# A change to a kernel

A Trainium2 kernel in Tile. Each change is traced through the code before it is run; then its result is given, and at the end why.

## The inputs

From the reference program:

~~~python
D_MODEL = 1024
BATCH = 1
SEQ = 1024
DEPTH = 1
A_WIDTH = 256
A_GROUPS = 4
A_GDIM = A_WIDTH // A_GROUPS
CHUNK = 128
B_WIDTH = 256
POOL_WINDOWS = (2, 4, 8, 16)
B_GROUPS = len(POOL_WINDOWS)
B_GDIM = B_WIDTH // B_GROUPS
C_HEADS = 4
C_HEAD_DIM = 64
C_VDIM = 2 * C_HEAD_DIM
C_QK_WIDTH = C_HEADS * 2 * C_HEAD_DIM
C_V_WIDTH = C_HEADS * C_VDIM
Q_BLOCK = 128
N_BUCKETS = 32
MAX_EXACT = 16
MAX_DISTANCE = 128
IN_COLS = 2 * A_WIDTH + B_WIDTH + 2 * C_QK_WIDTH + C_V_WIDTH
N_BRANCH = 3
D_FF = 2816
CONV_WIDTH = 3
EPS = 1e-6
kernel_name = 'hybrid_gated_parallel_block'
_drawn_inputs = setup_inputs
def setup_inputs(seed: int = 0) -> dict:
    key = jax.random.key(seed)
    ks = jax.random.split(key, 24)
    L, D = DEPTH, D_MODEL
    def nrm(k, shape, scale):
        return jax.random.normal(k, shape, jnp.float32) * scale
    def gain(k, shape):
        return 1.0 + nrm(k, shape, 0.05)
    return {
        'x': nrm(ks[0], (BATCH, SEQ, D), 1.0),
        'attn_norm_g': gain(ks[1], (L, D)),
        'w_in': nrm(ks[2], (L, D, IN_COLS), D ** -0.5),
        'w_gate': nrm(ks[3], (L, D, N_BRANCH * D), D ** -0.5),
        'b_gate': nrm(ks[4], (L, N_BRANCH * D), 0.01),
        'sgu_ln_g': gain(ks[5], (L, A_WIDTH)),
        'sgu_ln_b': nrm(ks[6], (L, A_WIDTH), 0.01),
        'sgu_w': nrm(ks[7], (L, A_GROUPS, CHUNK, CHUNK), CHUNK ** -0.5),
        'sgu_b': gain(ks[8], (L, A_GROUPS, CHUNK)),
        'proj_a': nrm(ks[9], (L, A_WIDTH, D), A_WIDTH ** -0.5),
        'pool_w': nrm(ks[10], (L, B_GROUPS, B_GDIM, B_GDIM), B_GDIM ** -0.5),
        'pool_scale': gain(ks[11], (L, B_WIDTH)),
        'proj_b': nrm(ks[12], (L, B_WIDTH, D), B_WIDTH ** -0.5),
        'diff_lam': nrm(ks[13], (L, 4, C_HEAD_DIM), 0.1),
        'diff_subln_g': gain(ks[14], (L, C_VDIM)),
        'proj_c': nrm(ks[15], (L, C_V_WIDTH, D), C_V_WIDTH ** -0.5),
        'w_out': nrm(ks[16], (L, D, D), D ** -0.5),
        'ffn_norm_g': gain(ks[17], (L, D)),
        'w_up': nrm(ks[18], (L, D, 2 * D_FF), D ** -0.5),
        'conv_w': nrm(ks[19], (L, CONV_WIDTH, D_FF), CONV_WIDTH ** -0.5),
        'conv_b': nrm(ks[20], (L, D_FF), 0.01),
        'w_down': nrm(ks[21], (L, D_FF, D), D_FF ** -0.5),
        'rel_bias': nrm(ks[22], (N_BUCKETS, C_HEADS), 0.5),
        'final_norm_g': gain(ks[23], (D,)),
    }
def setup_inputs(seed=0):
    import zlib
    import numpy as np
    out = dict(_drawn_inputs(seed))
    spreads = {}
    factors = {'b_gate': 8.0,
     'sgu_ln_g': 4.987,
     'sgu_ln_b': 59.285,
     'sgu_b': 3.891,
     'pool_scale': 2.778,
     'diff_lam': 8.0,
     'diff_subln_g': 2.968,
     'conv_b': 24.651,
     'ffn_norm_g': 3.481}
    for name, (base, spread) in spreads.items():
        noise = np.random.default_rng([zlib.crc32(name.encode()), seed]).standard_normal(out[name].shape)
        drawn = base * np.exp(spread * noise) if base else spread * noise
        out[name] = jnp.asarray(drawn.astype(out[name].dtype))
    for name, factor in factors.items():
        out[name] = (out[name] * factor).astype(out[name].dtype)
    return out
~~~

## The kernel

This version passes the check below. Parts that the changes do not touch are left out, as marked.

~~~python
import math
from contextlib import ExitStack
import numpy as np
import concourse.bass as bass
import concourse.tile as tile
from concourse import mybir
from concourse.masks import make_identity
from concourse._compat import with_exitstack
F32 = mybir.dt.float32
I32 = mybir.dt.int32
F32R = mybir.dt.float32r
AF = mybir.ActivationFunctionType
ALU = mybir.AluOpType
AX = mybir.AxisListType
P = 128
D = 1024
S = 1024
KT = D // P
NH = 512
DFF = 2816
FT = DFF // P
NHEAD = 4
NREL = 1151
PASSES = ((0, 0), (0, 1), (1, 0))
C_GA, C_GF, C_GO = 0, 8, 16
C_BG = 24
C_CB = C_BG + 24
C_CW = C_CB + FT
C_PS = C_CW + 3 * FT
C_SG = C_PS + 2
C_IW = C_SG + 1
C_CI = C_IW + 2
C_END = C_CI + 32
W_LG, W_LB = 0, 256
W_BS = 512
W_LAM = W_BS + 256
W_END = W_LAM + 256
@with_exitstack
def trunk_kernel(
# ... lines 40 to 50 left out
    w_qk: bass.AP,
    w_gate: bass.AP,
    w_proj: bass.AP,
    w_out: bass.AP,
# ... lines 55 to 57 left out
):
    nc = tc.nc
    PSUM = bass.MemoryType.PSUM
    const = ctx.enter_context(tc.tile_pool(name="const", bufs=1))
    sm = ctx.enter_context(tc.tile_pool(name="sm", bufs=2))
    cp = ctx.enter_context(tc.tile_pool(name="cp", bufs=6))
    wp = ctx.enter_context(tc.tile_pool(name="wp", bufs=13))
    ap_ = ctx.enter_context(tc.tile_pool(name="ap", bufs=34))
    dram = ctx.enter_context(tc.tile_pool(name="dram", bufs=1, space=bass.MemoryType.DRAM))
    cnt = [0]
    def nm(s):
        cnt[0] += 1
        return f"{s}_{cnt[0]}"
    def a4(shape=None, dt=F32, n="a"):
        return ap_.tile(shape or [P, S], dt, tag="a", name=nm(n))
    def w4(shape=None, dt=F32, n="w"):
        return wp.tile(shape or [P, S], dt, tag="w", name=nm(n))
    def c2(n="c", dt=F32):
        return cp.tile([P, NH], dt, tag="c", name=nm(n))
    def tiny(n, tag, bufs=4):
        return sm.tile([P, n], F32, tag=tag, name=nm(tag), bufs=bufs)
    def split(hi, lo, src, eng=None):
        nc.scalar.copy(hi, src)
        (eng or nc.vector).tensor_tensor(out=lo, in0=src, in1=hi.bitcast(F32), op=ALU.subtract)
    def half(j):
        return slice(j * NH, (j + 1) * NH)
    def accumulate(dst, src):
        nc.gpsimd.dma_start(out=dst, in_=src, accum_op=ALU.add)
    cs = const.tile([P, C_END], F32, name="cs")
    nc.sync.dma_start(out=cs, in_=cpk)
    ident = const.tile([P, P], F32, name="ident")
    make_identity(nc, ident)
    ones = const.tile([P, P], F32, name="ones")
    nc.vector.memset(ones, 1.0)
    RB = const.tile([P, S], F32, name="RB")
    def col(c):
        return cs[:, c:c + 1]
# ... lines 95 to 102 left out
        for _ in range(1 if act else 3):
# ... lines 104 to 107 left out
    def ss_cols(ps, sq, nt, nk, k):
        for t in range(nt):
            c = t * nk + k
            nc.tensor.matmul(ps[:, c:c + 1], lhsT=sq[:, t * P:(t + 1) * P], rhs=ones[:, 0:1],
                             start=True, stop=True)
    def bcast_rows(rs, nt, dst, pool):
        for g in range(0, nt, 4):
            pb = pool()
            for j in range(4):
                nc.tensor.matmul(pb[:, j * P:(j + 1) * P], lhsT=rs[:, g + j:g + j + 1].broadcast_to([P, P]),
                                 rhs=ident, start=True, stop=True)
            nc.scalar.copy(dst[:, g * P:(g + 4) * P], pb)
    def rms4(sq, hs, pool):
        rms4b(rms4a(sq, pool), hs, pool)
    def rms4a(sq, pool):
        ps = pool()
        ss_cols(ps, sq, 4, 1, 0)
        t = tiny(4, "ssum")
        nc.vector.tensor_scalar(out=t, in0=ps[:, :4], scalar1=1.0 / D, scalar2=1e-6, op0=ALU.mult, op1=ALU.add)
        return rsqrt(t, 4)
    def rms4b(r, hs, pool):
        bcast_rows(r, 4, RB[:, hs], pool)
    def add_sq(acc, blk, alloc):
        if acc is None:
            acc = alloc()
            nc.scalar.activation(out=acc, in_=blk, func=AF.Square)
            return acc
        sq = c2("sq")
        nc.scalar.activation(out=sq, in_=blk, func=AF.Square)
        accumulate(acc, sq)
        return acc
    def op1(src, n="op", eng=None):
        t = a4([P, 2, NH], F32R, n)
        split(t[:, 0, :], t[:, 1, :], src, eng)
        return t[:, 0, :], t[:, 1, :]
    def op2(src, alloc, n="op"):
        h, l = alloc([P, 2, NH], F32R, n + "h"), alloc([P, 2, NH], F32R, n + "l")
        split(h, l, src.rearrange("p (a b) -> p a b", a=2))
        return [(h[:, j, :], l[:, j, :]) for j in range(2)]
    def mm3(ps, w, x, first, last, more=False):
        for i, (a, b) in enumerate(PASSES):
            nc.tensor.matmul(ps, lhsT=w[a], rhs=x[b], start=first and i == 0, stop=last and i == 2,
                             skip_group_check=more)
    def wsl(w, j, n=P):
        return w[0][:, j * n:(j + 1) * n], w[1][:, j * n:(j + 1) * n]
    class Act:
        def __init__(self):
            self.b = [[None, None] for _ in range(KT)]
            self.T = [{} for _ in range(4)]
        def winograd(self, xt, j, T4=True):
            t, u = xt[j], xt[j + 4]
            b11, b12, b21, b22 = t[:, :NH], t[:, NH:], u[:, :NH], u[:, NH:]
            e = nc.vector
            e.tensor_tensor(out=b11, in0=b12, in1=b11, op=ALU.subtract)
            e.tensor_tensor(out=b12, in0=b22, in1=b12, op=ALU.subtract)
            e.tensor_tensor(out=b22, in0=b22, in1=b11, op=ALU.subtract)
            t1, t3 = op2(t, a4, "T")
            if T4:
                e.tensor_tensor(out=b21, in0=b21, in1=b22, op=ALU.subtract)
                t4, t2 = op2(u, a4, "T")
                self.T[j].update(T4=t4)
            else:
                t2 = op1(b22, "T2")
            self.T[j].update(T1=t1, T2=t2, T3=t3)
        def block(self, kt, j):
            if (kt // 4, j) != (0, 1):
                self.T[kt % 4]["B%d%d" % (kt // 4 + 1, j + 1)] = self.b[kt][j]
    def prepare(src, eng=nc.gpsimd):
        r1, r2 = w4(n="r1"), w4(n="r2")
        nc.sync.dma_start(out=r1, in_=src[0])
        nc.sync.dma_start(out=r2, in_=src[1])
        a11, a12, a22, a21 = r1[:, :NH], r1[:, NH:], r2[:, :NH], r2[:, NH:]
        s1, s2 = w4(n="s1"), w4(n="s2")
        sub = ALU.subtract
        eng.tensor_tensor(out=s1[:, :NH], in0=a21, in1=a22, op=ALU.add)
        eng.tensor_tensor(out=s1[:, NH:], in0=s1[:, :NH], in1=a11, op=sub)
        eng.tensor_tensor(out=s2[:, :NH], in0=a11, in1=a21, op=sub)
        eng.tensor_tensor(out=s2[:, NH:], in0=a12, in1=s1[:, NH:], op=sub)
        A11, A12 = op2(r1, w4, "A")
        S1, S2 = op2(s1, w4, "S")
        t = w4([P, 2, NH], F32R, "A22")
        split(t[:, 0, :], t[:, 1, :], a22)
        A22 = (t[:, 0, :], t[:, 1, :])
        S3, S4 = op2(s2, w4, "S")
        return A11, A12, A22, S1, S2, S3, S4
    def load_w(src):
        raw = w4(n="wr")
        nc.sync.dma_start(out=raw, in_=src)
        hi, lo = w4(dt=F32R, n="wh"), w4(dt=F32R, n="wl")
        split(hi, lo, raw)
        return hi, lo
    def strassen_pair(src, h, alloc_ps, mid=lambda: None):
        A11, A12, A22, S1, S2, S3, S4 = prepare(src) if isinstance(src, bass.AP) else src
        def prod(ps, w, tn, first, more):
            for j in range(4):
                mm3(ps, wsl(w, j), h.T[j][tn], first and j == 0, j == 3, more)
        def add(o, ps, c):
            nc.vector.tensor_tensor(out=o, in0=ps, in1=c, op=ALU.add)
        b1 = alloc_ps()
        prod(b1, A11, "B11", True, True)
        c_1 = c2()
        nc.scalar.copy(c_1, b1)
        b3 = alloc_ps()
        prod(b3, S1, "T1", True, True)
        prod(b1, S2, "T2", False, True)
        c_2 = c2()
        nc.scalar.copy(c_2, b1)
        mid()
        F1 = a4(n="F1")
        b2 = alloc_ps()
        prod(b2, A12, "B21", True, False)
        add(F1[:, :NH], b2, c_1)
        mid()
        prod(b1, S3, "T3", False, True)
        c_3 = c2()
        nc.scalar.copy(c_3, b1)
        F2 = a4(n="F2")
        add(F2[:, NH:], b3, c_3)
        mid()
        b4 = alloc_ps()
        prod(b4, A22, "T4", True, False)
        add(F2[:, :NH], b4, c_3)
        mid()
        prod(b3, S4, "B22", False, True)
        add(F1[:, NH:], b3, c_2)
        return F1, F2
    st1 = ExitStack()
    p1 = st1.enter_context(tc.tile_pool(name="p1", bufs=6, space=PSUM, reuse_waits="tile"))
    def pb1():
        return p1.tile([P, NH], F32, tag="b", name=nm("b"), bufs=6)
    def pm1():
        return p1.tile([P, NH], F32, tag="m", name=nm("m"), bufs=2)
    xt = [a4(n="x") for _ in range(KT)]
    h = Act()
    R8 = const.tile([P, 8], F32, name="R8")
    warm = tiny(1, "warm", 1)
    nc.scalar.activation(out=warm, in_=ones[:, 0:1], func=AF.Sqrt)
    def load_x(kt, j):
        i = nc.sync.dma_start(out=xt[kt][:, half(j)], in_=xT[kt, :, half(j)])
        if j == 1 and kt == 0:
            tc.keep_in_program_order(i)
    def scaled(kt, j):
        src = xt[kt][:, half(j)]
        t = a4([P, 2, NH], F32R, "hb")
        nc.scalar.mul(t[:, 0, :], src, col(C_GA + kt))
        nc.vector.scalar_tensor_tensor(out=t[:, 1, :], in0=src, scalar=col(C_GA + kt), in1=t[:, 0, :].bitcast(F32),
                                       op0=ALU.mult, op1=ALU.subtract)
        h.b[kt][j] = t[:, 0, :], t[:, 1, :]
        h.block(kt, j)
    acc = {}
    def squares(kt, j):
        k = 2 * j + kt % 2
        src = xt[kt][:, half(j)]
        sq = c2("acc" if kt < 2 else "sq")
        nc.scalar.activation(out=sq, in_=src, func=AF.Square)
        if kt < 2:
            acc[k] = sq
        else:
            nc.vector.tensor_tensor(out=acc[k], in0=acc[k], in1=sq, op=ALU.add)
    def factors(j):
        with tc.high_priority():
            nc.vector.tensor_tensor(out=acc[2 * j], in0=acc[2 * j], in1=acc[2 * j + 1], op=ALU.add)
            ps = pm1()
            ss_cols(ps, acc[2 * j], 4, 1, 0)
            t = tiny(4, "ssum")
            nc.vector.tensor_scalar(out=t, in0=ps[:, :4], scalar1=1.0 / D, scalar2=1e-6, op0=ALU.mult, op1=ALU.add)
            nc.vector.tensor_copy(R8[:, 4 * j:4 * j + 4], rsqrt(t, 4, j == 0))
    def gain(kt):
        nc.scalar.mul(xt[kt], xt[kt], col(C_GA + kt))
    def times_r(F, eng=None):
        (eng or nc.gpsimd).tensor_tensor(out=F, in0=F, in1=RB, op=ALU.mult)
    def load_parts(src, n, small=False):
        raw = None if small else a4(n="wr")
        hi, lo = w4(dt=F32R, n="wh"), w4(dt=F32R, n="wl")
        for k in range(n):
            sl = slice(k * S // n, (k + 1) * S // n)
            r = c2("wr") if small else raw[:, sl]
            nc.sync.dma_start(out=r, in_=src[:, sl])
            split(hi[:, sl], lo[:, sl], r)
            yield hi, lo
    pw = pm1()
    for _ in range(10):
        nc.tensor.matmul(pw[:, :P], lhsT=ones, rhs=ones, start=True, stop=True)
    gens = [load_parts(w_fm[i].rearrange("p a b -> p (a b)"), 4) for i in range(2)]
    load_x(0, 0)
    w_u = [next(g) for g in gens]
    load_x(1, 0)
    uT = [a4(n="uT") for _ in range(2)]
    vg = [a4([P, 4, 256], n="vg") for _ in range(2)]
    rb = const.tile([33, NHEAD], F32, name="rb")
    nc.sync.dma_start(out=rb, in_=rbx)
    frow = dram.tile([NHEAD, NREL], F32, name="frow")
    fsc = dram.tile([NHEAD, P, NREL], F32, name="fsc")
    def rel_bias():
        for c0 in range(0, NREL, NH):
            n = min(NH, NREL - c0)
            oh, fb = c2("oh"), c2("fb")
            nc.sync.dma_start(out=oh[:33, :n], in_=oneh[:, c0:c0 + n])
            pf = pm1()
            nc.tensor.matmul(pf[:NHEAD, :n], lhsT=rb, rhs=oh[:33, :n], start=True, stop=True)
            nc.scalar.mul(fb[:NHEAD, :n], pf[:NHEAD, :n], -1.0)
            nc.sync.dma_start(out=frow[:, c0:c0 + n], in_=fb[:NHEAD, :n])
        for hd in range(NHEAD):
            nc.sync.dma_start(out=fsc[hd], in_=frow[hd:hd + 1, :].broadcast_to([P, NREL]))
    def load_wide():
        wk = a4([P, W_END], n="wk")
        nc.sync.dma_start(out=wk, in_=wpk)
        wpp = a4([P, 6, P], n="wpp")
        wsm, pbd = wpp[:, 0:4], wpp[:, 4:6]
        nc.sync.dma_start(out=wsm, in_=wsT)
        nc.vector.memset(pbd, 0.0)
        nc.sync.dma_start(out=pbd[0:64, :, 0:64], in_=poolw[0])
        nc.sync.dma_start(out=pbd[64:128, :, 64:128], in_=poolw[1])
        for g in range(4):
            nc.gpsimd.affine_select(out=wsm[:, g, :], in_=wsm[:, g, :], pattern=[[1, P]],
                                    compare_op=ALU.is_ge, fill=0.0, base=0, channel_multiplier=-1)
        return wk, wsm, pbd
    def load_V():
        r = [[w4(n="wr") for _ in range(2)] for _ in range(2)]
        for c, k in ((0, 0), (0, 1), (1, 0), (1, 1)):
            nc.sync.dma_start(out=r[c][k], in_=w_tm[1 + c, k].rearrange("p a b -> p (a b)"))
        return r
    def evac_fm(dst, ps, j):
        nc.vector.tensor_tensor(out=dst[:, half(j)], in0=ps, in1=RB[:, half(j)], op=ALU.mult)
    def v_part(j, g, mid=lambda kt: None):
        ps = pb1()
        for t in range(2):
            tt = 2 * g + t
            for kt in range(KT):
                mm3(ps[:, t * 256:(t + 1) * 256], [o[:, tt * P:(tt + 1) * P] for o in h.b[kt][j]],
                    wsl(w_v[kt // 4], kt % 4, 256), kt == 0, kt == KT - 1)
                if kt % 2 == 0:
                    mid(4 * t + kt // 2)
        return ps
    def v_gelu(j, g, ps):
        for t in range(2):
            tt = 2 * g + t
            nc.scalar.activation(out=vg[j][:, tt, :], in_=ps[:, t * 256:(t + 1) * 256], func=AF.Gelu,
                                 scale=R8[:, 4 * j + tt:4 * j + tt + 1])
    def u_gelu(j, pu):
        for i in range(2):
            evac_fm(uT[i], pu[i], j)
            nc.scalar.activation(out=uT[i][:, half(j)], in_=uT[i][:, half(j)], func=AF.Gelu)
    for j in range(2):
        pu = [pb1() for _ in range(2)]
        for kt in range(KT):
            if j == 0 and kt in (1, 2, 3):
                for g in gens:
                    next(g)
            if j == 0 and kt in (1, 3):
                for k in range(kt + 1, kt + 3):
                    load_x(k, 0)
                if kt == 3:
                    load_x(6, 0)
                    load_x(7, 0)
            if j == 0 and kt == 3:
                w_v = [next(load_parts(w_tm[0, k].rearrange("p a b -> p (a b)"), 1)) for k in range(2)]
            if j == 0 and kt == 5:
                for k in range(KT):
                    load_x(k, 1)
# ... lines 368 to 373 left out
        if j == 0:
            pv = [v_part(0, 0, lambda k: squares(k, 0))]
            factors(0)
            for kt in range(KT):
                scaled(kt, 1)
            pv.append(v_part(0, 1))
        else:
            w_V = load_V()
            wk, wsm, pbd = load_wide()
            rel_bias()
            factors(1)
            pv = [v_part(1, 0)]
        with tc.high_priority():
            bcast_rows(R8[:, 4 * j:4 * j + 4], 4, RB[:, half(j)], pm1)
        u_gelu(j, pu)
        if j == 1:
            pv.append(v_part(1, 1))
        for g in range(2):
            v_gelu(j, g, pv[g])
    for kt in range(KT):
        gain(kt)
    lam = const.tile([P, 4], F32, name="lam")
    for j in range(2):
        a = wk[:, W_LAM + 128 * j:W_LAM + 128 * j + 64]
        b = wk[:, W_LAM + 128 * j + 64:W_LAM + 128 * j + 128]
        lsc = c2("lsc")[:, :64]
        nc.vector.tensor_tensor(out=lsc, in0=a, in1=b, op=ALU.mult)
        nc.vector.tensor_reduce(out=lam[:, j:j + 1], in_=lsc, axis=AX.X, op=ALU.add)
    qk_d = dram.tile([8, 2, P, S], F32, name="qk_d")
    v_d = dram.tile([8, P, NH], F32, name="v_d")
    y_d = dram.tile([4, P, S], F32, name="y_d")
    g_d = dram.tile([24, P, S], F32, name="g_d")
    x1_d = dram.tile([KT, P, S], F32, name="x1_d")
    act_d = dram.tile([FT, P, S], F32, name="act_d")
    def values():
        (a11, a12), (a21, a22) = w_V
        TT, sub = nc.vector.tensor_tensor, ALU.subtract
        def operand(raw):
            hi, lo = w4(dt=F32R, n="wh"), w4(dt=F32R, n="wl")
            split(hi, lo, raw)
            return hi, lo
        def prod(banks, w, tn, first, more):
            for t in range(4):
                for j in range(4):
                    x, y = [o[:, t * P:(t + 1) * P] for o in h.T[j][tn]], wsl(w, j, 256)
                    dst = banks[t // 2][:, t % 2 * 256:t % 2 * 256 + 256]
                    if first and j == 0 and t % 2 == 0:
                        opens = nc.tensor.matmul(dst, lhsT=x[0], rhs=y[0], start=True, stop=False,
                                                 skip_group_check=True)
                    elif first and j == 0:
                        with tc.issue_after(opens.ins):
                            nc.tensor.matmul(dst, lhsT=x[0], rhs=y[0], start=False, stop=False, skip_group_check=True)
                    if first and j == 0:
                        for a, b in PASSES[1:]:
                            nc.tensor.matmul(dst, lhsT=x[a], rhs=y[b], start=False, stop=False, skip_group_check=True)
                    else:
                        mm3(dst, x, y, False, j == 3, True)
        def copies(dst, banks):
            for b in range(2):
                nc.scalar.copy(dst[b], banks[b])
            return dst
        def store(o, banks, c, r, i):
            for b in range(2):
                TT(out=o[b], in0=banks[b], in1=c[b], op=ALU.add)
                for t in range(2):
                    sl = o[b][:, t * 256:(t + 1) * 256]
                    nc.scalar.mul(sl, sl, R8[:, 4 * i + 2 * b + t:4 * i + 2 * b + t + 1])
                tt = 4 * i + 2 * b
                nc.sync.dma_start(out=v_d[tt:tt + 2, :, r * 256:(r + 1) * 256].rearrange("t p c -> p t c"),
                                  in_=o[b].rearrange("p (t c) -> p t c", t=2))
        def wide(n):
            t = w4([P, 2, NH], n=n)
            return [t[:, 0, :], t[:, 1, :]]
        A11, A12 = operand(a11), operand(a12)
        b1, b2 = ([pb1() for _ in range(2)] for _ in range(2))
        prod(b1, A11, "B11", True, True)
        c1 = copies([c2("v") for _ in range(2)], b1)
        yield
        s1, s2 = w4(n="s1"), w4(n="s2")
        TT(out=s1, in0=a21, in1=a22, op=ALU.add)
        TT(out=s2, in0=s1, in1=a11, op=sub)
        prod(b2, A12, "B21", True, False)
        store(c1, b2, c1, 0, 0)
        S1 = operand(s1)
        yield
        b3 = [pb1() for _ in range(2)]
        prod(b3, S1, "T1", True, True)
        S2 = operand(s2)
        TT(out=a21, in0=a11, in1=a21, op=sub)
        TT(out=a12, in0=a12, in1=s2, op=sub)
        yield
        prod(b1, S2, "T2", False, True)
        k2 = copies(wide("c2"), b1)
        S3 = operand(a21)
        yield
        prod(b1, S3, "T3", False, True)
        k3 = copies(wide("c3"), b1)
        store([c2("v") for _ in range(2)], b3, k3, 1, 1)
        A22 = operand(a22)
        yield
        b4 = [pb1() for _ in range(2)]
        prod(b4, A22, "T4", True, False)
        store(k3, b4, k3, 1, 0)
        S4 = operand(a12)
        yield
        prod(b3, S4, "B22", False, True)
        store(k2, b3, k2, 0, 1)
        yield
    def layer_norm():
        mv = const.tile([P, 8, 2], F32, name="mv")
        for c in range(8):
            st = tiny(6, "st")
            nc.vector.bn_stats(out=st, in_=vg[c // 4][:, c % 4, :])
            nc.vector.bn_aggr(out=mv[:, c, :], in_=st)
        va = tiny(8, "va")
        nc.vector.tensor_scalar(out=va, in0=mv[:, :, 1], scalar1=1e-5, scalar2=None, op0=ALU.add)
        vr = rsqrt(va, 8, False)
        for c in range(8):
            sl = vg[c // 4][:, c % 4, :]
            nc.vector.tensor_scalar(out=sl, in0=sl, scalar1=mv[:, c, 0:1], scalar2=vr[:, c:c + 1],
                                    op0=ALU.subtract, op1=ALU.mult)
        for g in range(2):
            for off, op in ((W_LG, ALU.mult), (W_LB, ALU.add)):
                bc = wk[:, off:off + 256].unsqueeze(1).broadcast_to([P, 4, 256])
                nc.vector.tensor_tensor(out=vg[g], in0=vg[g], in1=bc, op=op)
    def pooling(zb):
        for f in range(2):
            z = zb[f]
            cur, wdw = z, 1
            nst = 2 if f == 0 else 4
            for step in range(nst):
                nx = w4(n="pw")
                r = slice(0, 128)
                if step == nst - 1:
                    r = slice(64, 128)
                    nc.scalar.copy(nx[0:64], cur[0:64])
                nc.vector.tensor_copy(nx[r, :wdw], cur[r, :wdw])
                nc.vector.tensor_tensor(out=nx[r, wdw:], in0=cur[r, wdw:], in1=cur[r, :S - wdw], op=ALU.add)
                cur, wdw = nx, wdw * 2
                yield
            hd16 = tiny(16, "h16", 2)
            nc.vector.tensor_tensor(out=hd16, in0=cur[:, :16], in1=cs[:, C_CI + 16 * f:C_CI + 16 * f + 16], op=ALU.mult)
            nc.vector.tensor_tensor(out=hd16, in0=hd16, in1=z[:, :16], op=ALU.subtract)
            nc.vector.scalar_tensor_tensor(out=z, in0=cur, scalar=col(C_IW + f), in1=z, op0=ALU.mult,
                                           op1=ALU.subtract)
            nc.vector.tensor_copy(z[:, :16], hd16)
            yield
    def gating(f):
        for g in range(4):
            ps = pm1()
            pv = ps.rearrange("p (c g t) -> p c g t", c=2, g=2)
            for c in range(2):
                ch = 2 * g + c
                nc.tensor.matmul(pv[:, c], lhsT=vg[ch // 4][:, ch % 4, f * P:(f + 1) * P],
                                 rhs=wsm[:, 2 * f:2 * f + 2, :], start=True, stop=True)
            ya = c2("ya")
            for k in range(2):
                r = slice(64 * k, 64 * k + 64)
                yv = ya[r, :256].rearrange("p (c t) -> p c t", c=2)
                bs = wk[r, W_BS + f * P:W_BS + (f + 1) * P].unsqueeze(1).broadcast_to([64, 2, P])
                nc.vector.tensor_tensor(out=yv, in0=pv[r, :, k, :], in1=bs, op=ALU.add)
            us = uT[f][:, g * 256:(g + 1) * 256]
            nc.gpsimd.tensor_tensor(out=us, in0=ya[:, :256], in1=us, op=ALU.mult)
        nc.sync.dma_start(out=y_d[f], in_=uT[f])
    def pool_out(f, z):
        for j in range(2):
            pb = pm1()
            nc.tensor.matmul(pb, lhsT=pbd[:, f, :], rhs=z[:, half(j)], start=True, stop=True)
            yb = c2("yb")
            nc.scalar.mul(yb, pb, col(C_PS + f))
            nc.sync.dma_start(out=y_d[2 + f, :, half(j)], in_=yb)
    for j in range(4):
        h.winograd(xt, j)
    vs = values()
    next(vs)
    layer_norm()
    next(vs)
    next(vs)
    gating(0)
    next(vs)
    gating(1)
    next(vs)
    next(vs)
    wB = prepare(w_qk[0])
    next(vs)
    zb = strassen_pair(wB, h, pb1)
    for z in zb:
        times_r(z, nc.vector)
    def store_qk(i, Fs, eng=None):
        for n_, F in enumerate(Fs):
            times_r(F, eng)
            hi, lo = a4(dt=F32R, n="qh"), a4(dt=F32R, n="ql")
            sc = -0.125 if n_ == 0 else 1.0
            nc.scalar.mul(hi, F, sc)
            nc.vector.scalar_tensor_tensor(out=lo, in0=F, scalar=sc, in1=hi.bitcast(F32),
                                           op0=ALU.mult, op1=ALU.subtract)
            nc.sync.dma_start(out=qk_d[4 * n_ + i, 0], in_=hi.bitcast(F32))
            nc.sync.dma_start(out=qk_d[4 * n_ + i, 1], in_=lo.bitcast(F32))
    for i in range(NHEAD - 1):
        ops = prepare(w_qk[1 + i])
        if i == 0:
            pl = pooling(zb)
        store_qk(i, strassen_pair(ops, h, pb1, lambda: next(pl, None)), nc.vector)
    for _ in pl:
        pass
    def pool_outs():
        for f in range(2):
            for _ in range(2):
                yield
            pool_out(f, zb[f])
    po_ = pool_outs()
    def load_head(hd):
        H = heads[hd] = dict(qkl=[])
        for c in range(2):
            q, kh, kl = (a4(dt=F32R, n=n) for n in ("qs", "kh", "kl"))
            r = slice(64 * c, 64 * c + 64)
            for dst, src in ((q[0:64], qk_d[hd, 0, r]), (q[64:128], qk_d[hd, 1, r]),
                             (kh[0:64], qk_d[4 + hd, 0, r]), (kh[64:128], qk_d[4 + hd, 0, r]),
                             (kl[0:64], qk_d[4 + hd, 1, r]), (kl[64:128], qk_d[4 + hd, 1, r])):
                nc.sync.dma_start(out=dst.bitcast(F32), in_=src)
            H["qkl"].append((q, kh, kl))
            if c == 0:
                H["T"] = a4(n="T")
                base = fsc[hd]
                skew = bass.AP(tensor=base.tensor, offset=base.offset + P - 1, ap=[[NREL - 1, P], [1, S]])
                nc.sync.dma_start(out=H["T"], in_=skew)
            yield
        H["V"] = a4([P, 8, P], n="V")
        nc.sync.dma_start(out=H["V"], in_=v_d[:, :, hd * P:(hd + 1) * P].rearrange("t p c -> p t c"))
        yield
        H["s0"], H["ss"] = tiny(8, "s0", 2), tiny(8, "so", 2)
        H["O"] = a4([P, 8, P], n="O")
    heads = {}
    first_head = load_head(0)
    JP = (3, 2, 0, 1)
    JL = (3, 2, 1, 0)
    tiles = [(hd, 2 * jp + 1 - k) for hd in range(NHEAD) for jp in (JP if hd < 3 else JL) for k in range(2)]
    st, AH = {}, {}
    score_bank = [pm1]
    def scores(t, c):
# ... lines 614 to 616 left out
        H = heads[hd]
        W = (i + 1) * P
        if c == 0:
            if W <= NH:
                b = a4([P, 2, NH], n="sc")
                st[t] = dict(pr=[b[:, 0, :], b[:, 1, :]], s=[])
            else:
                st[t] = dict(pr=[a4(n="sc"), a4(n="sc")], s=[])
        q, kh, kl = H["qkl"][c]
        sc_ = st[t]["pr"][c]
        mx = tiny(2, "mx")
        chunks = [(0, min(NH, W))] + ([(NH, W - NH)] if W > NH else [])
        for n_, (c0, n) in enumerate(chunks):
            ps = score_bank[0]()
            qs = q[:, i * P:(i + 1) * P]
            nc.tensor.matmul(ps[:, :n], lhsT=qs, rhs=kh[:, c0:c0 + n], start=True, stop=False)
            nc.tensor.matmul(ps[:, :n], lhsT=qs, rhs=kl[:, c0:c0 + n], start=False, stop=True)
            o = (7 - i) * P + c0
            nc.vector.tensor_tensor_reduce(
                out=sc_[:, c0:c0 + n], in0=ps[:, :n], in1=H["T"][:, o:o + n], scale=1.0,
                scalar=mx[:, 0:1] if n_ else 3.0e38,
                op0=ALU.add, op1=ALU.min, accum_out=mx[:, n_:n_ + 1])
        nm_ = mx[:, n_:n_ + 1]
        sum_ = H["s0"][:, i:i + 1] if c == 0 else tiny(1, "s1")
        nc.scalar.activation(out=sc_[:, :W], in_=sc_[:, :W], func=AF.Exp, bias=nm_, scale=-1.0, accum_out=sum_)
        st[t]["s"].append(sum_)
    for n_ in range(12):
        Fs = strassen_pair(w_gate[n_], h, pb1, lambda: next(po_, None))
        for k, F in enumerate(Fs):
            m = 2 * n_ + k
            times_r(F)
            nc.scalar.activation(out=F, in_=F, func=AF.Sigmoid, bias=col(C_BG + m), scale=1.0)
            nc.sync.dma_start(out=g_d[m], in_=F)
    zero = tiny(1, "zero", 1)
    nc.gpsimd.tensor_scalar(out=zero, in0=Fs[0][:, S - 1:], scalar1=0.0, scalar2=None, op0=ALU.mult)
    nc.scalar.activation(out=lam[:, 2:4], in_=lam[:, 0:2], func=AF.Exp, bias=zero)
    lam_init = 0.8 - 0.6 * math.exp(0.0)
    nlam = const.tile([P, 1], F32, name="nlam")
    nc.vector.tensor_tensor(out=nlam, in0=lam[:, 3:4], in1=lam[:, 2:3], op=ALU.subtract)
    nc.vector.tensor_scalar(out=nlam, in0=nlam, scalar1=-lam_init, scalar2=None, op0=ALU.add)
    def first_tiles():
        for _ in range(2):
            next(first_head)
        yield
        for _ in first_head:
            pass
        yield
        scores(0, 0)
        yield
    early = first_tiles()
    last_qk = strassen_pair(w_qk[NHEAD], h, pb1, lambda: next(early, None))
    for _ in early:
        pass
    st1.close()
    def pb3():
        return p3.tile([P, NH], F32, tag="b", name=nm("b"), bufs=8)
    def strassen_full(src, w, nsl, x_d, out, done, tail=None, LL=4):
        vec, sub, add = nc.vector, ALU.subtract, ALU.add
        LS, LP = 2, 2
        items = [(p, j) for p in (0, 1, 2, 3, 5, 4) for j in range(nsl)]
        RATE = 3
        T = {}
        def blocks(j):
            t, u = src(j), src(j + nsl)
            return t[:, :NH], t[:, NH:], u[:, :NH], u[:, NH:]
        def operand(alloc, blk, n):
            t = alloc([P, 2, NH], F32R, n)
            split(t[:, 0, :], t[:, 1, :], blk)
            return t[:, 0, :], t[:, 1, :]
        halves = {}
        def wh(p, k, lo_, c):
            if (p, c, k // 2) not in halves:
                n = min(2, nsl - k // 2 * 2)
                t = w4([P, 2, NH], n="fr")
                nc.sync.dma_start(out=t[:, :n, :], in_=w[lo_ + k // 2 * 2:lo_ + k // 2 * 2 + n, :, half(c)].rearrange(
                    "t p c -> p t c"))
                halves[p, c, k // 2] = t
            return halves[p, c, k // 2][:, k % 2, :]
        def wfull(p, j):
            if (p, j) not in halves:
                t = w4(n="fr")
                nc.sync.dma_start(out=t, in_=w[j])
                halves[p, j] = t
            return halves[p, j]
        s2 = {}
        def keep(j):
            if j // 2 not in s2:
                s2[j // 2] = w4([P, 2, NH], n="S2")
            return s2[j // 2][:, j % 2, :]
        def loads(p, j):
# ... lines 707 to 742 left out
        def splits(p, j):
            T[p, j] = [(operand(w4, wb, "fw"), operand(a4, tb, "ft")) for wb, tb in T[p, j]]
        def mm(banks, op, j, first, more, n=nsl):
            wo, to = op
            for d in range(4):
                mm3(banks[d], (wo[0][:, d * P:(d + 1) * P], wo[1][:, d * P:(d + 1) * P]), to,
                    first and j == 0, j == n - 1, more)
        B = {}
        bg = []
        def later(due, f, *a):
            bg.append((due, f, a))
        def start(d, j, bank):
            t = out(d, j)
            nc.scalar.copy(t, bank)
            accumulate(t, x_d[d, :, half(j)])
        def plus(d, j, bank):
            t = out(d, j)
            vec.tensor_tensor(out=t, in0=t, in1=bank, op=ALU.add)
        def fin(d, j, due):
            for f in done(d, j):
                later(due, f)
        def after(p):
            R4 = range(4)
            if p == 0:
                for d in R4:
                    later(1, start, d, 0, B[0][d])
            if p == 1:
                for d in R4:
                    plus(d, 0, B[1][d])
                for d in R4:
                    fin(d, 0, 3)
            if p == 2:
                for d in R4:
                    start(d, 1, B[0][d])
                for d in R4:
                    later(3, start, 4 + d, 1, B[2][d])
            if p == 3:
                for d in R4:
                    start(4 + d, 0, B[0][d])
                    later(4, plus, 4 + d, 1, B[0][d])
                for d in R4:
                    fin(4 + d, 1, 5)
            if p == 5:
                for d in R4:
                    plus(d, 1, B[2][d])
                    fin(d, 1, 5)
            if p == 4:
                for d in R4:
                    plus(4 + d, 0, B[4][d])
                    fin(4 + d, 0, 6)
        seq = (0, 1, 2, 3, 5, 4)
        NL = 4 if tail else 0
        hold = []
        stages = [[loads, LL, 0], [sums, LS, 0], [splits, LP, 0]]
        for n in range(-LL, len(items)):
            for st_ in stages:
                ahead = n + st_[1] + (NL if tail and n >= len(items) - nsl else 0)
                while st_[2] <= min(ahead, len(items) - 1):
                    st_[0](*items[st_[2]])
                    st_[2] += 1
            if n >= 0:
                p, j = items[n]
                if j == 0:
                    for u in [u for u in bg if u[0] < seq.index(p)]:
                        bg.remove(u)
                        u[1](*u[2])
                if j == 0 and p in (0, 1, 2, 4):
                    B[p] = [pb3() for _ in range(4)]
                ops = T.pop((p, j))
                if p == 4 and j >= nsl - NL:
                    hold.append(ops[0])
                elif p == 2:
                    mm(B[0], ops[0], j, False, True)
                    mm(B[2], ops[1], j, True, True)
                else:
                    mm(B[(0, 1, 2, 0, 4, 2)[p]], ops[0], j, p in (0, 1, 4), p not in (1, 4), nsl - NL * (p == 4))
                for u in bg[:RATE]:
                    bg.remove(u)
                    u[1](*u[2])
                if p == 4 and tail:
                    if j == nsl - NL - 1:
                        for d in range(4):
                            plus(4 + d, 0, B[4][d])
                elif j == nsl - 1:
                    after(p)
            yield
        for u in bg:
            u[1](*u[2])
# ... lines 831 to 836 left out
    ngain = const.tile([P, KT], F32, name="ngain")
    nc.scalar.mul(ngain, cs[:, C_GF:C_GF + KT], -1.0)
    tprep = [], []
    def op_g(src, g, n):
        t = a4([P, 2, NH], F32R, n)
        nc.scalar.mul(t[:, 0, :], src, g)
        nc.vector.scalar_tensor_tensor(out=t[:, 1, :], in0=src, scalar=g, in1=t[:, 0, :].bitcast(F32),
                                       op0=ALU.mult, op1=ALU.subtract)
        return t[:, 0, :], t[:, 1, :]
    def done1(d, j):
# ... lines 847 to 849 left out
        STT = nc.vector.scalar_tensor_tensor
        def store():
            nc.sync.dma_start(out=x1_d[d, :, half(j)], in_=blk)
        def square():
            if j not in stat:
                stat[j] = a4([P, NH], n="ssb")
                nc.scalar.activation(out=stat[j], in_=blk, func=AF.Square)
            else:
                sq = c2("sq")
                nc.scalar.activation(out=sq, in_=blk, func=AF.Square)
                accumulate(stat[j], sq)
        def operand():
            if (d // 4, j) == (1, 1):
                nc.scalar.mul(blk, blk, g2)
                hh.b[d][j] = op1(blk, "hb")
            else:
                hh.b[d][j] = op_g(blk, col(C_GF + d), "hb")
            hh.block(d, j)
        b = x1[i][:, :NH], x1[i][:, NH:], x1[i + 4][:, :NH], x1[i + 4][:, NH:]
        def t1():
            nc.vector.tensor_tensor(out=b[0], in0=b[1], in1=b[0], op=ALU.subtract)
            hh.T[i]["T1"] = op_g(b[0], g1, "T1")
        def t2():
            STT(out=b[1], in0=b[1], scalar=n1, in1=b[3], op0=ALU.mult, op1=ALU.add)
            STT(out=b[3], in0=b[0], scalar=n1, in1=b[3], op0=ALU.mult, op1=ALU.add)
            hh.T[i]["T2"] = op1(b[3], "T2")
        def t3():
            hh.T[i]["T3"] = op1(b[1], "T3")
        def t4():
            STT(out=b[2], in0=b[2], scalar=g2, in1=b[3], op0=ALU.mult, op1=ALU.subtract)
            hh.T[i]["T4"] = op1(b[2], "T4")
# ... lines 881 to 889 left out
    p2 = st2.enter_context(tc.tile_pool(name="p2", bufs=2, space=PSUM, reuse_waits="tile"))
    def pt2(tag, bufs):
        def f():
            return p2.tile([P, NH], F32, tag=tag, name=nm(tag), bufs=bufs)
        return f
    score_bank[0], pat, pms, pmm = pt2("sc", 3), pt2("at", 2), pt2("ms", 1), pt2("mm", 2)
    def combine(t):
        if not 0 <= t < len(tiles):
            return
        W = (tiles[t][1] + 1) * P
        pr, sums = st[t]["pr"], st[t]["s"]
        nr = tiny(1, "nr")
        nc.vector.reciprocal(out=nr, in_=sums[1])
        nc.vector.scalar_tensor_tensor(out=nr, in0=nr, scalar=sums[0], in1=nlam, op0=ALU.mult, op1=ALU.mult)
        nc.vector.scalar_tensor_tensor(out=pr[0][:, :W], in0=pr[1][:, :W], scalar=nr, in1=pr[0][:, :W],
                                       op0=ALU.mult, op1=ALU.add)
    def transpose(t, g):
# ... lines 907 to 915 left out
        for b in range(n):
            nc.tensor.transpose(pt[:, b * P:(b + 1) * P], st[t]["pr"][0][:, (4 * g + b) * P:(4 * g + b + 1) * P], ident)
        nc.scalar.copy(AH[t][:, 4 * g:4 * g + n, :], pt[:, :n * P].rearrange("p (b q) -> p b q", q=P))
    def attend(t):
        hd, i = tiles[t]
        H = heads[hd]
        po = pms()
        for kb in range(i + 1):
            nc.tensor.matmul(po[:, :P], lhsT=AH[t][:, kb, :], rhs=H["V"][:, kb, :], start=kb == 0, stop=kb == i)
            if kb % 4 == 3:
                yield
        nc.scalar.copy(H["O"][:, i, :], po[:, :P])
        junk = c2("sq")
        nc.scalar.activation(out=junk[:, :P], in_=po[:, :P], func=AF.Square, accum_out=H["ss"][:, i:i + 1])
        yield
    ycv = [[None, None] for _ in range(NHEAD)]
    def sub_norm(hd, js, pool):
        H = heads[hd]
# ... lines 934 to 941 left out
        for k in range(0, n, 4):
            O = H["O"][:, c, :][:, k:k + 4, :]
            nc.vector.tensor_tensor(out=O, in0=O, in1=r_[:, k:k + 4].unsqueeze(2).broadcast_to([P, 4, P]), op=ALU.mult)
        yield
        for j in js:
            pt = pool()
            for b in range(4):
                nc.tensor.transpose(pt[:, b * P:(b + 1) * P], H["O"][:, 4 * j + b, :], ident)
            ycv[hd][j] = op_g(pt, col(C_SG), "yc")
            yield
    def load_p(m, g, eng=nc.vector):
        raw = c2(n="pr")
        nc.sync.dma_start(out=raw, in_=w_proj[m, :, 4 * g:4 * g + 4, :].rearrange("p a b -> p (a b)"))
        hl = w4([P, 2, NH], F32R, "ph")
        split(hl[:, 0, :], hl[:, 1, :], raw, eng)
        return hl[:, 0, :], hl[:, 1, :]
    def load_yab(i):
        raw = w4(n="yr")
        nc.sync.dma_start(out=raw, in_=y_d[i])
        h, l = w4([P, 2, NH], F32R, "yv"), w4([P, 2, NH], F32R, "yv")
        split(h, l, raw.rearrange("p (a b) -> p a b", a=2))
        return [(h[:, j, :], l[:, j, :]) for j in range(2)]
    mg = []
    abs_ = {}
    def ab(m):
        if m not in abs_:
            abs_[m] = a4(n="ga"), a4(n="gb"), load_p(m, 0)
            nc.sync.dma_start(out=abs_[m][0], in_=g_d[m])
            nc.sync.dma_start(out=abs_[m][1], in_=g_d[8 + m])
        return abs_[m]
    def merge_ab():
        for m in range(KT):
            ga, gb, whl = ab(m)
            for j in range(2):
                if j == 1 and m < KT - 1:
                    ab(m + 1)
                for g, k in ((ga, 0), (gb, 2)):
# ... lines 979 to 982 left out
                    if (g, j) == (gb, 1):
                        accumulate(ga, gb)
                        mg.append(ga)
                    yield
    filler = merge_ab()
    avs = iter(())
    nxt = iter(())
    gcs, wcs = {}, {}
    def pre_c(m):
        if m < KT and m not in gcs:
            gcs[m] = a4(n="gc")
            nc.sync.dma_start(out=gcs[m], in_=g_d[16 + m])
            wcs[m] = load_p(m, 1, nc.vector)
    def merge_c(banks):
        for n_, (j, m) in enumerate((j, m) for j in (1, 0) for m in range(KT)):
            for k in range(3):
                pre_c(m + k)
            ps = banks[n_ % len(banks)]()
            for ki in range(NHEAD):
                mm3(ps, wsl(wcs[m], ki), ycv[ki][j], ki == 0, ki == NHEAD - 1)
            gc = gcs[m][:, half(j)]
            nc.vector.tensor_tensor(out=gc, in0=ps, in1=gc, op=ALU.mult)
            accumulate(mg[m][:, half(j)], gc)
            yield
    wo = strassen_full(lambda k: mg[k], w_out, 4, xT, lambda d, j: x1[d][:, half(j)], done1)
    LL = 4
    mc = merge_c([pmm, pmm, *score_bank * 3, pat, pat])
    lates = []
    for t in range(len(tiles) + 3):
# ... lines 1012 to 1014 left out
        if t == 2:
            store_qk(NHEAD - 1, last_qk)
        if t % 8 == 3 and t < 24:
            nxt = load_head(hd + 1)
        if t % 8 >= 3:
            next(nxt, None)
        if t:
            scores(t, 0)
        transpose(t - 2, 0)
        next(avs, None)
        if t >= 1:
            next(filler, None)
        scores(t, 1)
        combine(t - 1)
        transpose(t - 2, 1)
        for _ in avs:
            pass
        u = t - 3
        if u >= 0 and u % 8 == 7 and u < 31:
            lates.append(sub_norm(tiles[u][0], (0, 1), pmm))
        if u == 27:
            lates.append(sub_norm(3, (1,), pmm))
        if 0 <= t - 2 < 32:
            avs = attend(t - 2)
        if lates and next(lates[0], 0) == 0:
            lates.pop(0)
        if t >= 29:
            pre_c(t - 29)
        if t >= 34:
            next(mc)
    for _ in avs:
        pass
    for _ in filler:
        pass
    for g in lates:
        for _ in g:
            pass
    lates = sub_norm(3, (0,), pms)
    n_ = 0
    for _ in mc:
        next(lates, None)
        n_ += 1
        if 10 <= n_ < 10 + LL:
            next(wo)
    for _ in lates:
        pass
    st2.close()
    p3 = ctx.enter_context(tc.tile_pool(name="p3", bufs=8, space=PSUM, reuse_waits="tile"))
    for n, _ in enumerate(wo):
# ... lines 1064 to 1067 left out
    F0 = [a4(n="F1"), a4(n="F2")]
    for n_, j in enumerate((1, 0)):
        ps = [pb3() for _ in range(2)]
        for kt in range(KT):
            for k in range(2):
                mm3(ps[k], wsl(w0[k], kt if k == 0 else (kt + 4) % 8), hh.b[kt][j], kt == 0, kt == KT - 1)
            if kt >= 2:
                for f in tprep[n_][:2]:
                    f()
                    tprep[n_].remove(f)
            if kt == KT - 1:
                for f in tprep[n_]:
                    f()
        for k in range(2):
            nc.scalar.copy(F0[k][:, half(j)], ps[k])
    def rms_mid():
        for j in (1, 0):
            rs[j] = rms4a(stat[j], pb3)
            yield
            rms4b(rs[j], half(j), pb3)
            yield
        stat.clear()
    def ffn_act(f, F1, F2):
        def cw(k):
            return col(C_CW + 3 * f + k)
# ... lines 1093 to 1104 left out
    def act_tile(f):
        if f not in act:
            act[f] = a4(n="act")
            nc.sync.dma_start(out=act[f], in_=act_d[f])
        return act[f]
    x2 = {}
    ndone[:] = [0, 0]
    def out2(d, j):
        if (d // 2, j) not in x2:
            x2[d // 2, j] = a4([P, 2, NH], n="x2")
        return x2[d // 2, j][:, d % 2, :]
    def scale_out(k, j, sl, r, eng):
        for d in (2 * k, 2 * k + 1):
            xs = out2(d, j)[:, sl]
            if eng is nc.gpsimd:
                nc.scalar.mul(xs, xs, col(C_GO + d))
                eng.tensor_tensor(out=xs, in0=xs, in1=r, op=ALU.mult)
            else:
                eng.scalar_tensor_tensor(out=xs, in0=xs, scalar=col(C_GO + d), in1=r, op0=ALU.mult, op1=ALU.mult)
        o = outT[2 * k:2 * k + 2, :, half(j)]
        nc.sync.dma_start(out=o[:, :, sl].rearrange("d p c -> p d c"), in_=x2[k, j][:, :, sl])
    def done2(d, j):
        blk = out2(d, j)
        def square():
            stat[j] = add_sq(stat.get(j), blk, lambda: a4([P, NH], n="ssb"))
        def final():
            ndone[j] += 1
            if ndone[j] == 8:
                warm = tiny(1, "warm", 1)
                nc.scalar.activation(out=warm, in_=ones[:, 0:1], func=AF.Sqrt)
                rms4(stat[j], half(j), pb3)
                later2.extend(range(4))
        return [square, final]
    later2 = []
    def tail2(hold):
        for k in later2:
            scale_out(k, 1, slice(0, NH), RB[:, half(1)], nc.gpsimd)
        NQ = 2
# ... lines 1143 to 1145 left out
        def ss(q, src, k):
            for t in range(nt):
                nc.tensor.matmul(sums[q][:, 5 * t + k:5 * t + k + 1], lhsT=src[:, t * P:(t + 1) * P],
                                 rhs=ones[:, 0:1], start=True, stop=True)
        def finish(q):
# ... lines 1151 to 1199 left out
    def last_pair():
        for _ in range(LL2):
            next(wd)
        yield
        ffn_act(FT - 2, *prev)
        yield
    lp = last_pair()
    for f in range(1, FT):
        ops = w1 if f == 1 else prepare(w_up[f], nc.vector if f == 2 else nc.gpsimd)
        F = strassen_pair(ops, hh, pb3, lambda: next(lp if f == FT - 1 else rm, None))
# ... lines 1210 to 1214 left out
    for _ in range(3):
        next(wd)
    ffn_act(FT - 1, *prev)
    for _ in wd:
        pass
def _t5_bucket():
    n = np.maximum(np.arange(1024), 0)
    nf = np.maximum(n, 1).astype(np.float32)
    import jax.numpy as jnp
    large = 16 + (jnp.log(jnp.asarray(nf) / 16) / math.log(128 / 16) * 16).astype(jnp.int32)
    large = np.minimum(np.asarray(large), 31)
    return np.where(n < 16, n, large)
# ... lines 1227 to 1229 left out
    def cols(v, n):
        return v.reshape(n, P).T
    def blocks(w):
        n = w.shape[1] // P
        return c(w.reshape(KT, P, n, P).transpose(2, 1, 0, 3))
    def pairs(wa, wb):
        a, b = (w.reshape(2, 4, P, -1, P).transpose(3, 2, 0, 1, 4) for w in (wa, wb))
        return c(np.stack([a, b[:, :, ::-1]], 1).reshape(-1, 2, P, D))
# ... lines 1238 to 1281 left out
_INS = ['xT', 'cpk', 'wpk', 'oneh', 'rbx', 'wsT', 'poolw', 'w_fm', 'w_tm', 'w_qk', 'w_gate',
        'w_proj', 'w_out', 'w_up', 'w_down']
def kernel(**inputs):
    import concourse.bacc as _bacc
    from concourse.bass_utils import run_bass_kernel_spmd as _run
    arrays = _layout({k: np.asarray(v) for k, v in inputs.items()})
    nc = _bacc.Bacc("TRN2", target_bir_lowering=False, num_devices=1)
    args = [nc.dram_tensor(f"in_{n}", arrays[n].shape, F32, kind="ExternalInput").ap() for n in _INS]
    out = nc.dram_tensor("out", (KT, P, S), F32, kind="ExternalOutput").ap()
    with tile.TileContext(nc, schedule_with_timeline_sim=True) as tc:
        trunk_kernel(tc, *args, out)
    r = _run(nc, [{f"in_{n}": arrays[n] for n in _INS}], core_ids=[0])
    return np.ascontiguousarray(r.results[0]["out"].reshape(D, S).T)[None]
~~~

## The check

Each version is built for the chip and then run in the instruction-level simulator with its race detector on. The run must end, and the outputs must be finite and agree with the reference within bounds. A version can fail by a data race, a semaphore race, a deadlock, NaN or inf, wrong values, a read of memory that it has not written, or a refusal by the build. The simulator fills memory that was never written with NaN and refuses most reads of bytes that still belong to an earlier tile. Tile gives a tile its slot at its first write; tiles of one tag take their slots in the order in which the code first writes them, while other ready work may be reordered; a deadlock over slots is found when the kernel is built.

## Change 1, to the kernel above

~~~diff
--- before.py
+++ after.py
@@ -144,10 +144,11 @@
         h, l = alloc([P, 2, NH], F32R, n + "h"), alloc([P, 2, NH], F32R, n + "l")
         split(h, l, src.rearrange("p (a b) -> p a b", a=2))
         return [(h[:, j, :], l[:, j, :]) for j in range(2)]
+    last_mm = [None]
     def mm3(ps, w, x, first, last, more=False):
         for i, (a, b) in enumerate(PASSES):
-            nc.tensor.matmul(ps, lhsT=w[a], rhs=x[b], start=first and i == 0, stop=last and i == 2,
-                             skip_group_check=more)
+            last_mm[0] = nc.tensor.matmul(ps, lhsT=w[a], rhs=x[b], start=first and i == 0, stop=last and i == 2,
+                                          skip_group_check=more)
     def wsl(w, j, n=P):
         return w[0][:, j * n:(j + 1) * n], w[1][:, j * n:(j + 1) * n]
     class Act:
@@ -310,7 +311,7 @@
         for hd in range(NHEAD):
             nc.sync.dma_start(out=fsc[hd], in_=frow[hd:hd + 1, :].broadcast_to([P, NREL]))
     def load_wide():
-        wk = a4([P, W_END], n="wk")
+        wk = w4([P, W_END], n="wk")
         nc.sync.dma_start(out=wk, in_=wpk)
         wpp = a4([P, 6, P], n="wpp")
         wsm, pbd = wpp[:, 0:4], wpp[:, 4:6]
@@ -522,10 +523,11 @@
         for g in range(4):
             ps = pm1()
             pv = ps.rearrange("p (c g t) -> p c g t", c=2, g=2)
-            for c in range(2):
-                ch = 2 * g + c
-                nc.tensor.matmul(pv[:, c], lhsT=vg[ch // 4][:, ch % 4, f * P:(f + 1) * P],
-                                 rhs=wsm[:, 2 * f:2 * f + 2, :], start=True, stop=True)
+            with tc.issue_after(last_mm[0].ins):
+                for c in range(2):
+                    ch = 2 * g + c
+                    nc.tensor.matmul(pv[:, c], lhsT=vg[ch // 4][:, ch % 4, f * P:(f + 1) * P],
+                                     rhs=wsm[:, 2 * f:2 * f + 2, :], start=True, stop=True)
             ya = c2("ya")
             for k in range(2):
                 r = slice(64 * k, 64 * k + 64)
@@ -547,13 +549,11 @@
     vs = values()
     next(vs)
     layer_norm()
-    next(vs)
-    next(vs)
+    for _ in range(4):
+        next(vs)
     gating(0)
     next(vs)
     gating(1)
-    next(vs)
-    next(vs)
     wB = prepare(w_qk[0])
     next(vs)
     zb = strassen_pair(wB, h, pb1)
@@ -580,7 +580,8 @@
         for f in range(2):
             for _ in range(2):
                 yield
-            pool_out(f, zb[f])
+            with tc.issue_after(last_mm[0].ins):
+                pool_out(f, zb[f])
     po_ = pool_outs()
     def load_head(hd):
         H = heads[hd] = dict(qkl=[])
@@ -773,7 +774,8 @@
                     fin(d, 0, 3)
             if p == 2:
                 for d in R4:
-                    start(d, 1, B[0][d])
+                    with tc.high_priority():
+                        start(d, 1, B[0][d])
                 for d in R4:
                     later(3, start, 4 + d, 1, B[2][d])
             if p == 3:
~~~

### Trace

1. The hunks, in order.
 - `mm3` stores its last matmul in `last_mm[0]`.
 - `wk` moves from tag "a" (34 slots) to tag "w" (13 slots).
 - `gating` matmuls (PSUM tag "m") get an `issue_after` edge.
 - `gating(0)` and `gating(1)` move to after the 5th and 6th `next(vs)`.
 - `pool_out` gets an `issue_after` edge.
 - `start(d, 1, B[0][d])` runs under `tc.high_priority()`.

2. `last_mm`: who writes it before the first read? `prod` in `values` sends j=1..3 through `mm3`, so when `gating(0)` is traced the name holds the final "T3" matmul. For `pool_out(0)` it holds a matmul of the first gate pair. `.ins` is already used as `opens.ins` on a matmul result. The list is defined in the kernel body, above every closure that uses it. No unset read.

3. `wk` size: W_END = 512+256+256 = 1024 floats = 4096 bytes, exactly one "w" slot. Slot counts are fixed by `bufs`, so no space is added. Its only writer is the `wpk` DMA. The `lam` loop, `layer_norm` and `gating` read it, all later, under the returned name.

4. "w" slots before `values`: `w_u` holds 4 (two hi/lo pairs), `w_v` 4, `load_V` 4, and `wk` is the 13th. That is 13 of 13. The next tiles are A11 hi/lo and A12 hi/lo. They take the slots of `w_u`, which is needed for the `pu` products (those lines are partly left out), then s1, s2, S1 hi/lo take `w_v`'s four after `v_part(1,1)`. None of those releases needs a later "w" tile.

5. "w" slots inside `values`, with `wk` held to the end of `gating(1)`. At S2: wk 1, the raws 4, A12 2, s1 and s2 2, S1 2, S2 2 = 13, with A11 released by the B11 product. A12 and s1 are released by earlier work too. For k2 and S3, A12, s1, S1, s2 and a11 have had their last uses. At S4: wk, a12, k2, k3, A22 2, S4 2 = 8, plus S3 2 if still draining. Nothing before `gating(1)` needs the slot of `wk`.

6. `prepare(w_qk[0])` follows `gating(1)` and writes r1, r2, s1, s2, A 2, S 2, A22 1, S3/S4 2 = 11. With wk, k2 and S4 (2) that would be 15, so some must wait. They wait for `gating(1)`, for the S4 product and for the last store; the seventh `next(vs)` allocates no "w" tile. So these waits end.

7. The new edge on `gating` could close a circle: the T3 product needs all of `winograd`, and `winograd` needs "a" slots that gating might release. Count "a". Operand tiles `hb` kept: 16 less the four of (0,1) = 12. uT 2, vg 2, wpp 1. That is 17, plus the 8 `xt` = 25. Each `winograd` writes four tiles and ends with two `xt` released. Before j=3: 25+12-6 = 31. Its T1/T3 pair gives 33, `t` goes, 32, and T4/T2 gives 34.

8. 34 equals `bufs=34`, so it fits with no help from gating. With `wk` still in "a" it would be 35, and the 35th tile would need uT[0] released by `gating(0)`, which now sits behind T3. Moving `wk` avoids that circle. The four dropped `hb` tiles are last read in `v_part(1, ·)`, and the raw "wr" tiles by their splits, both ahead of `winograd` with no wait on it.

9. After `winograd` "a" holds 33. F1 of `zb` makes 34; F2 needs a release, and `gating` supplies it (two `vg`, two `uT`). Gating's edges point only to T3 and T4 products, which write no "a" tile. No cycle there.

10. Tag "c": `ya` now follows the `c2("v")` pair of the fifth step. c1 is released by `store(c1, b2, ...)` and the pair by its v_d DMAs. Neither depends on gating. Tag "m" has two banks, each read by a Vector add of gating. `pv` tiles are new `pm1` tiles, so no bank is shared with the open accumulations of b1, b3.

11. Values of `gating`: both matmuls have `start=True` into different columns of one bank and neither accumulates later. The Trainium skill says a start clears written-bits and not data, so the second does not harm the first. `vg` is normalised earlier by `layer_norm`, and reading it later changes nothing.

12. `pool_out` edge: mid calls 3 and 5 reach `pool_out(0)` and `pool_out(1)`. Could an earlier matmul need a slot that pool_out frees? At store_qk a plain count gives 28 operands, wpp, zb 2, F 2, hi, lo = 35, one above 34. Would the former code have relied on an early pool_out? Its `yb` is of tag "c" and is first written after the c tiles of heads 1 and 2, whose adds write F tiles that come after that `lo` in tag "a". So an early `pool_out` was not open before either, and the passing code does not depend on it. The count is then stricter than the builder at that point, and the edge removes no way out. This one-slot disagreement leaves some doubt.

13. In the gate pairs, F1 and F2 make 28+1+2+2 = 33, so the matmul named by the edge is reachable.

14. `high_priority` on `start`: the copy still reads B[0] after the last matmul of p == 2 into it (tracked), and `accumulate` follows the copy by the written tile. The `plus` at p==5 follows by the same tile. In the second use `out2` makes a new "a" tile, whose first write keeps the code's order. ScalarE reads PSUM and writes SBUF, and the accumulate stays on gpsimd as the Trainium skill requires for accumulating DMAs. Its data dependencies are unchanged; `loads` and `sums` are partly left out and are not judged.

15. Weighing: the riskiest access is the last T4/T2 split of `winograd`, which needs the 34th "a" slot while gating is held behind T3; `wk = w4(...)` provides it. The "w" side closes in steps 4 to 6. No race or value change was found, so a pass is expected, with a slot deadlock the main remaining risk.

Verdict before the run: it passes the check (chance of passing: 77 in 100).

### Result

The version deadlocked.

~~~text
DeadlockException: Deadlock detected!
Tile ql_212_1539 (needed by I-1541, InstTensorScalarPtr from kernel.py::568) is waiting for a slot of tag 'a' of pool 'ap' (bufs=34); all of that tag's slots are held by F1_182_1337, F1_203_1467, F2_185_1366, F2_207_1500, Th_100_711, Th_102_718, Th_104_723, Th_106_730, Th_108_735, Th_94_694, Th_96_699, Th_98_706, Tl_101_712, Tl_103_719, Tl_105_724, Tl_107_731, Tl_109_736, Tl_95_695, Tl_97_700, Tl_99_707, hb_23_131, hb_24_148, hb_25_163, hb_32_194, hb_33_203, hb_34_220, hb_35_229, hb_36_238, hb_54_346, hb_55_349, hb_56_352, hb_57_355, qh_211_1538, wpp_75_503.
Tile b_278_1869 (needed by I-1870, InstMatmult from kernel.py::150) is waiting for a slot of tag 'b' of pool 'p1' (bufs=6); all of that tag's slots are held by b_228_1591, b_232_1622, b_237_1659, b_256_1745, b_259_1773, b_262_1803.
Tile s1_293_1989 (needed by I-1991, InstTensorTensor from kernel.py::183) is waiting for a slot of tag 'w' of pool 'wp' (bufs=13); all of that tag's slots are held by A22_275_1862, Ah_271_1854, Al_272_1855, Sh_224_1572, Sh_252_1726, Sh_273_1858, Sh_276_1865, Sl_225_1573, Sl_253_1727, Sl_274_1859, Sl_277_1866, r1_291_1985, r2_292_1986.
If the tiles on a line above must be live at the same time, raise bufs= for their tag or give some of them another tag.
  line 1293, in kernel: with tile.TileContext(nc, schedule_with_timeline_sim=True) as tc:
~~~

## Trying a fix

Step 12 explains its count away. Line one of the message lists 34 holders of tag "a": 12 `hb`, 16 `Th`/`Tl`, `wpp_75`, the `zb` pair F1_182 and F2_185, head 0's F1_203 and F2_207, and qh_211. The 35th tile, ql_212, needs one back. `yb` of tag "c" does not gate that: `zb[0]` is last read by the two matmuls of `pool_out(0)`, which need only the two "m" banks. The unedged code can issue them early and free F1_182. The `issue_after` on `pool_out` now ties them to the T3 product of the first gate pair, behind later heads whose F tiles follow ql_212 in tag "a". That closes the circle; the "b" and "w" lines are queued behind it. The edge must name a matmul reachable without ql_212. Head 0's last one qualifies, because qh_211 already needs the whole of F1_203. The edges on `gating` point only to products that need no later "a" slot.

~~~diff
--- before.py
+++ after.py
@@ -575,4 +575,6 @@
             pl = pooling(zb)
         store_qk(i, strassen_pair(ops, h, pb1, lambda: next(pl, None)), nc.vector)
+        if i == 0:
+            pool_mm = last_mm[0].ins
     for _ in pl:
         pass
@@ -581,5 +583,5 @@
             for _ in range(2):
                 yield
-            with tc.issue_after(last_mm[0].ins):
+            with tc.issue_after(pool_mm):
                 pool_out(f, zb[f])
     po_ = pool_outs()
~~~

Before qh_211 is written, head 0's last matmul has been issued, so the new edge is already met when ql_212 waits. The "w" holders show no `pw` tile, so pooling is past that tag. Both matmuls of `pool_out(0)` can then run, free F1_182 and bring 35 down to 34. No slot or value is added. The remaining risk is a later fault that this one hid, in the gate pairs or from the prioritised `start`; it seems small. Chance of passing: 87 in 100.

The patched version passed the check.

The run confirms that moving the target of the edge suffices; the patched version was not run on a chip. It cures the fault for the check: `pool_out(0)` may free F1_182 before `ql_212` is written. It gives up part of the change, the hold behind gate-pair matmuls, for both `pool_out` calls. The same mend covers `pool_out(1)`. No run tested the `gating`, `wk` or `high_priority` hunks alone.

## Why change 1 failed

The rule is one of slots: an edge may not hold the last reader of a tile behind an instruction that cannot be reached before a first write still waiting for that tile's slot, when no other tile of the tag can be released for that write. It follows from the message and from the fixed order of first writes within a tag.

Before the change no edge stood on `pool_out(0)`. A pooled `zb[0]`, whose last step is traced at head 0's third `mid` call, and two free "m" banks were enough for its matmuls.

On a chip. The build stops while the instructions are being ordered, so no program exists and nothing reaches a chip.

The trace in hindsight. Step 12 found the decisive number, "35, one above 34", then explained it away: "The count is then stricter than the builder at that point, and the edge removes no way out." The count was exact.

The false premise was that an early `pool_out` needs `yb`. The last readers of `zb[f]` are its `nc.tensor.matmul` calls, writing `pm1` banks; `yb` is written afterwards from `pb`. `p1.tile(..., tag="m", ..., bufs=2)` and `pool_out` showed that before the run.

Step 13 called the named matmul reachable from 33 tiles in the gate pair, without asking whether the program gets past head 0's `ql`. Step 15 then ranked `winograd` as the riskiest place, though its 34 does fit.

To carry over. When an ordering edge is added to an instruction that is the last reader of a tile, count the tile's tag at every first write between the old earliest issue point and the edge's target. Free the tile at its last read, here the matmul and not the later evacuation, and treat a count one above `bufs` as a dependence on early issue until a printed line refutes it.
